# A change to a kernel

A Trainium2 kernel in raw Bass. Each change is traced through the code before it is run; then its result is given, and at the end why.

## The inputs

From the reference program:

~~~python
D_MODEL = 1024
BATCH = 1
SEQ = 1024
DEPTH = 1
HEAD_DIM = 64
D_MIX = D_MODEL
D_ATTN = D_MIX // 2
D_SGU = D_MIX - D_ATTN
N_ATTN_HEADS = D_ATTN // HEAD_DIM
N_SGU_GROUPS = D_SGU // HEAD_DIM
SGU_GROUP_DIM = D_SGU // N_SGU_GROUPS
D_IN_PROJ = 3 * D_ATTN + 2 * D_SGU
DILATED_BRANCHES = ((128, 1), (512, 4), (2048, 16))
SGU_CHUNK = 128
D_FF = 4 * D_MODEL
N_REL_BUCKETS = 32
REL_MAX_DISTANCE = 1024
RMS_EPS = 1e-6
LN_EPS = 1e-5
NEG_INF = -1e30
N_HEADS = 8
N_KV_HEADS = 2
ATTN_WIDTH = N_HEADS * HEAD_DIM
CONV_CH = D_MODEL - ATTN_WIDTH
N_IDX_HEADS = 8
IDX_DIM = 64
TOPK_MAX = 256
CONV_K = 31
D_FF_2 = 4 * D_MODEL
ROPE_THETA = 500000.0
Q_BLOCK = 128
EPS = 1e-6
SPLITS = (ATTN_WIDTH, N_KV_HEADS * HEAD_DIM, N_KV_HEADS * HEAD_DIM,
          N_IDX_HEADS * IDX_DIM, IDX_DIM, N_IDX_HEADS, 2 * CONV_CH)
D_IN = ATTN_WIDTH + 4 * N_KV_HEADS * HEAD_DIM // 2 + N_IDX_HEADS * IDX_DIM + IDX_DIM + N_IDX_HEADS + 2 * CONV_CH
_drawn_inputs = setup_inputs
def setup_inputs(seed=0):
    out = dict(first_inputs(seed))
    for name, value in second_inputs(seed + 1).items():
        if name != "x":
            out[name + "_2"] = value
    return out
def setup_inputs(seed=0):
    import zlib
    import numpy as np
    out = dict(_drawn_inputs(seed))
    spreads = {}
    factors = {'sgu_ln_b': 5.699,
     'b_ada_2': 6.038,
     'g_mix_2': 8.0,
     'conv_b_2': 56.694,
     'conv_norm_g_2': 44.689,
     'conv_norm_b_2': 64.0,
     'g_mlp_2': 8.0,
     'g_final_2': 8.408}
    for name, (base, spread) in spreads.items():
        noise = np.random.default_rng([zlib.crc32(name.encode()), seed]).standard_normal(out[name].shape)
        drawn = base * np.exp(spread * noise) if base else spread * noise
        out[name] = __import__('jax').numpy.asarray(drawn.astype(out[name].dtype))
    for name, factor in factors.items():
        out[name] = (out[name] * factor).astype(out[name].dtype)
    return out
~~~

## The kernel

This version passes the check below. Parts that the changes do not touch are left out, as marked.

~~~python
from contextlib import ExitStack
import numpy as np
import concourse.bass as bass
from concourse import mybir
F32 = mybir.dt.float32
F32R = mybir.dt.float32r
U32 = mybir.dt.uint32
U8 = mybir.dt.uint8
I32 = mybir.dt.int32
ACT = mybir.ActivationFunctionType
ALU = mybir.AluOpType
AX = mybir.AxisListType
P = 128
S = 1024
# ... lines 15 to 17 left out
NT = S // P
DH = 64
HEADS = 8
ATT = HEADS * DH
D_FF = 4 * D
GROUPS = D_FF // D
TOPK = 256
TOPK_TILE = TOPK // P
CONV_K = 31
PAD = 32
LEAD = PAD - (CONV_K - 1)
PHASES = 4
# ... lines 30 to 42 left out
IN2, N_IN2 = FFN1 + 16 * GROUPS, 19
OUT2 = IN2 + N_IN2
FFN2 = OUT2 + 8
FF_PARTS, FF_TILES = 8, 4
# ... lines 47 to 67 left out
A_WLO = A_WHI + 8192
A_XT = A_WLO + 8192
A_XH = A_XT + 32768
# ... lines 71 to 105 left out
    for part in range(FF_PARTS):
# ... lines 107 to 132 left out
    last = {unit[:2]: at for at, unit in enumerate(FF_UNITS)}
    return sorted(last, key=lambda slab: last[slab])
# ... lines 135 to 138 left out
    def __init__(self, sem, n=0):
        self.sem, self.n = sem, n
# ... lines 141 to 143 left out
    def wait(self, eng, by=0):
# ... lines 145 to 147 left out
def build(nc, slabs, ada, xT, vecs, lnrow, sgu_wT, rel_bias, positions, consts, hot, outT, dbg=None):
    ctx = ExitStack()
    def at(name, shape, off, dt=F32):
        return nc.alloc_sbuf_tensor_at(name, shape, dt, offset=off)
    def sem(name):
        return ctx.enter_context(nc.semaphore(name))
# ... lines 154 to 211 left out
    TILE = [at(f"TILE{b}", [P, S], A_R + 57344 + 4096 * b) for b in range(3)]
# ... lines 213 to 228 left out
    QI = at("QI", [P, 4, S], o); YC = at("YC", [P, 4, S], o); o += 16384
    KI = at("KI", [P, S], o); o += 4096
    SC = at("SC", [P, N_SCORE], o); o += 4 * N_SCORE
# ... lines 232 to 235 left out
    T2 = [at(f"T2_{b}", [P, S], o + 4096 * b) for b in range(2)]; o += 8192
    T1 = at("T1", [P, S], o); o += 4096
    assert o <= nc.sbuf_usable_end
    ANG = [at(f"ANG{b}", [P, S], A_XH + 4096 * b) for b in range(2)]
    TURN, ROUND = at("TURN", [P, S], A_XH + 8192), at("ROUND", [P, S], A_XH + 12288)
    POSI = at("POSI", [P, S], A_XH + 16384, I32)
    M2 = [at(f"M2_{r}", [P, 4, S], A_XH + 16384 * r, F32R) for r in range(2)]
    KS2 = [at(f"KS2_{r}", [P, S], A_COS + 4096 * r, F32R) for r in range(2)]
    KL2 = [at(f"KL2_{r}", [P, S], at_r, F32R) for r, at_r in enumerate((A_COS + 8192, A_XL + 24576))]
    XP = [at(f"XP{b}", [P, PHASES, N_BLOCK], A_COS + 12288 + 4224 * b) for b in range(2)]
    assert A_COS + 12288 + 2 * 4224 <= nc.sbuf_usable_end
    WT = [at("WT0", [P, 4, PHASES, PHASES * BLOCKS], A_R + 38400), at("WT1", [P, 4, PHASES, PHASES * BLOCKS], A_XL + 28672)]
    BAND = [at(f"BAND{b}", [P, PHASES * BLOCKS, CB], at_b) for b, at_b in enumerate((A_R + 24576, A_R + 29184, A_R + 33792, A_WHI, A_WLO))]
    VO2 = [at(f"VO2_{r}", [P, NT, P], at_r) for r, at_r in enumerate((A_R + 40960, A_R + 20480))]
# ... lines 250 to 258 left out
    o = A_XT
    CU = at("CU", [P, 4, S + PAD], o); o += 16 * (S + PAD)
    by_phase = lambda t: t.rearrange("p (n q) -> p q n", q=PHASES)
    CUQ = CU[:, :, :].rearrange("p j (q n) -> p j q n", q=PHASES)
    LEAD_N = PAD // PHASES
    SIG = at("SIG", [P, S], o); A_SIG = o; o += 4096
    JUNK = at("JUNK", [P, 2, S], o, U8); JUNK2 = at("JUNK2", [P, S], o, mybir.dt.bfloat16); o += 2 * S
    DGM_LAST = [at(f"DGM_LAST{b}", [P, 4, P], o + 4096 * b, F32R) for b in range(2)]
    TK1 = at("TK1", [P, S], o); o += 4096
    TK2 = at("TK2", [P, S], o); o += 4096
# ... lines 269 to 274 stand in the diff
    TP = [nc.alloc_psum_tensor(f"TP{b}", [P, 2, HALF], F32) for b in range(2)]
    x_spill = nc.dram_tensor("x_spill", [D, S], F32, kind="Internal").ap()
    tab_spill = nc.dram_tensor("tab_spill", [HEADS * N_TABLE], F32, kind="Internal").ap()
    tiled = lambda t: t.rearrange("(k p) t -> p k t", p=P)
    xT_v, spill_v, out_v = tiled(xT), tiled(x_spill), tiled(outT)
    RB = small("RB", 8)
    var = small("var", NT)
# ... lines 282 to 292 left out
    wi = small("wi", NT * 8)
    NQ = NT - TOPK_TILE
# ... lines 295 to 308 left out
    psum_free = [sem(f"psum_free{b}") for b in range(2)]
# ... lines 310 to 341 left out
    dve_seq, act_seq, pool_seq = sem("dve_seq"), sem("act_seq"), sem("pool_seq")
    xre_loaded = [sem(f"xre_loaded{b}") for b in range(4)]
    xt_ready = sem("xt_ready")
    spilled, x_back = sem("spilled"), sem("x_back")
    usq_ready, u_hi, u_split = sem("usq_ready"), sem("u_hi"), sem("u_split")
    ada_loaded = [sem(f"ada_loaded{b}") for b in range(2)]
    ada_prod, ada_red, mod_col, mod_ready = sem("ada_prod"), sem("ada_red"), sem("mod_col"), sem("mod_ready")
    silc_ready = sem("silc_ready")
# ... lines 350 to 356 stand in the diff
    conv_ready, conv_mean, conv_centred = sem("conv_ready"), sem("conv_mean"), sem("conv_centred")
    cand_ready, act_counted = sem("cand_ready"), sem("act_counted")
    unit_done, unit_hi, unit_lo, sums_made = sem("unit_done"), sem("unit_hi"), sem("unit_lo"), sem("sums_made")
    relued, squared, op_hi, op_lo, op_made = sem("relued"), sem("squared"), sem("op_hi"), sem("op_lo"), sem("op_made")
    bank_read, part_copied, part_added = sem("bank_read"), sem("part_copied"), sem("part_added")
    cleared, out_stored, mask01 = sem("cleared"), sem("out_stored"), sem("mask01")
    def V(name, k=0):
# ... lines 364 to 366 left out
    Gf, TPf = [flat(t) for t in G], [flat(t) for t in TP]
    UNITS2 = [(i, r) for i in range(NT) for r in ((0, 1) if i < NT - 1 else (1, 0))]
    STEPS = [(u, c) for u, (i, r) in enumerate(UNITS2) for c in range(i + 1)]
    last_step = [max(n for n, (v, _) in enumerate(STEPS) if v == u) for u in range(len(UNITS2))]
    MIN_AHEAD = 2
    def least_by(n):
        u, c = STEPS[n]
        ahead, length = u + MIN_AHEAD, UNITS2[u][0] + 1
        if ahead % 2 == 0 and UNITS2[u][0] + 1 >= TOPK_TILE:
# ... lines 376 to 384 left out
    PE_TILES = 3
    PE_GROUPS = PHASES * PE_TILES
# ... lines 387 to 401 left out
    def halves(h):
        a, b = slice(0, DH), slice(DH, P)
        return (b, a) if h % 2 else (a, b)
# ... lines 405 to 412 left out
    def far_keys(back, tile):
        c, a = divmod(tile, 2)
        first = S - 1 - c - 4 * (P * a + P - 1)
# ... lines 416 to 450 left out
    assert [u for u in range(len(UNITS2)) if last_step[u] + PV_BEHIND >= len(STEPS)] == [LAST2]
# ... lines 452 to 480 left out
    def _(sp):
# ... lines 482 to 500 left out
        def to_phases(j):
            sp.wait_ge(glu_ready, j + 1)
            sp.wait_ge(pool_seq, 3)
            sp.wait_ge(roped, 10)
            if j > 1:
                sp.wait_ge(conv_out, OUT_OF_TILE * (j - 1))
            for q in range(PHASES):
                for g in range(PHASES):
                    sp.dma_start(XP[j % 2][CB * q:CB * (q + 1), g, :], CUQ[CB * g:CB * (g + 1), j, q, :]).then_inc(phases_ready, 16)
# ... lines 510 to 533 left out
        for s in range(1, len(FF_SLABS)):
            kind, n = FF_SLABS[s]
            b = (FFN2 + s) % 2
            part, at_n = divmod(n, FF_TILES)
            first = FFN2 + 16 * (part // 2)
# ... lines 539 to 544 left out
            else:
                cols = slice(HALF * (part % 2), HALF * (part % 2 + 1))
                sp.dma_start(raw[b][:, :].rearrange("p (a n) -> p a n", a=2),
                             slabs[first + 8 + at_n:first + 8 + at_n + 5:4, :, cols].rearrange("a p n -> p a n")).then_inc(raw_loaded[b], 16)
        sp.wait_ge(out_stored, 16 * KT_N)
    @block.gpsimd
    def _(pool):
        pseq = Tally(pool_seq)
# ... lines 553 to 556 left out
        pool.dma_start(tab_spill.rearrange("(h n) -> h n", h=HEADS), TAB[0:HEADS, :]).then_inc(tab_stored, 16)
# ... lines 558 to 576 left out
        for b in range(2):
            other = halves(b)[1]
            one = ones[other, :].unsqueeze(1).broadcast_to([DH, NT, P])
            for t in (KLO, QHR):
                pool.tensor_tensor(t[b][other, :].rearrange("p (t c) -> p t c", c=P), one, one, ALU.subtract).then_inc(zeros_set, 1)
# ... lines 582 to 586 left out
        def low_parts(h):
            own, other = halves(h)
# ... lines 589 to 595 left out
            pool.tensor_tensor(in_class(QHL[h % 2][other, :]), by_class(QT[own, h // 2, :]),
                               in_class(QHL[h % 2][own, :].bitcast(F32)), ALU.subtract).then_inc(lows_ready, 1)
            pool.wait_ge(operands_ready, 4 * h + 2)
            pool.wait_ge(lows_ready, 2 * h + 1)
            pool.tensor_tensor(KLO[h % 2][own, ::-1], KT[own, h // 2, :], KH[h % 2][own, ::-1].bitcast(F32),
                               ALU.subtract).then_inc(lows_ready, 1)
            pool.wait_ge(lows_ready, 2 * h + 2)
        def scale_head(h):
            own = halves(h)[0]
            pool.wait_ge(inverse_ready, h + 1)
            pool.wait_ge(values_ready, min(h + 3, HEADS))
            if h:
                pool.wait_ge(att_scaled, h)
            pool.tensor_tensor(ATTN[h // 2][own, :], OL[h % 2][own, :], ATTN[h // 2][own, :], ALU.mult).then_inc(att_scaled, 1)
        def head_values(h):
# ... lines 611 to 614 left out
            pool.tensor_copy(VONE[h % 2][:, :, h % 2 * DH:(h % 2 + 1) * DH],
                             VV[:, :, h * DH:(h + 1) * DH]).then_inc(values_ready, 1)
# ... lines 617 to 619 left out
        for b in range(2):
            head_values(b)
            pool.memset(VONE[b][:, :, (1 - b) * DH:(2 - b) * DH], 1.0).then_inc(ones_set, 1)
# ... lines 623 to 653 left out
        pool.dma_start(spill_v, XT[:, :, :]).then_inc(spilled, 16)
# ... lines 655 to 669 left out
        pool.wait_ge(slab_done, 1 + IN2 - 8)
# ... lines 671 to 678 left out
            pool.wait_ge(ada_loaded[b], 16 * 24)
            pool.tensor_tensor(ADA[b][:, :, :], ADA[b][:, :, :],
                               silc[:, :].unsqueeze(2).broadcast_to([P, KT_N, P]), ALU.mult).then_inc(ada_prod, 1)
        pool.wait_ge(spilled, 16)
        pool.wait_ge(slab_done, 1 + IN2)
        residual_tiles(spill_v)
        pool.wait_ge(xt_ready, 2 * KT_N)
# ... lines 686 to 705 stand in the diff
        pool.memset(WT[0][:, :, :, :], 0.0).then_inc(wt_zero, 1)
        pool.wait_ge(wt_zero, 1)
        for q in range(PHASES):
            for g in range(PHASES):
                first = PHASES + 1 - q
                w = vecs[CB * g:CB * (g + 1), VCOL["conv_w"]:VCOL["conv_w"] + 4 * CONV_K].rearrange("p (j k) -> p j k", j=4)
                pool.dma_start(WT[0][CB * q:CB * (q + 1), :, g, first:first + CONV_K], w).then_inc(wt_ready, 16)
        def scale_unit(u):
# ... lines 714 to 716 left out
            for odd in range(2):
                if u or odd:
                    pool.wait_ge(att2_scaled, 2 * u + odd)
                by_head = lambda t: t[0:DH, :].rearrange("p (j q) -> p j q", j=4)[:, odd::2, :]
                own = slice(odd * DH, (odd + 1) * DH)
                pool.tensor_tensor(QT2[own, 2 * r:2 * r + 2, i * P:(i + 1) * P], by_head(OL2[u % 2]), by_head(INV[u % 2]),
# ... lines 723 to 730 left out
        pool.wait_ge(phases_ready, PHASES_OF_TILE * PE_TILES)
# ... lines 732 to 735 left out
        def weight_sums(pair):
# ... lines 737 to 742 left out
            pool.tensor_tensor(out[:, 0:2, :], quarter[:, 2, :].unsqueeze(1).broadcast_to([P, 2, UNIT_COLS]), quarter[:, 0:4:3, :],
                               ALU.subtract).then_inc(sums_made, 1)
            pool.wait_ge(sums_made, 3 * pair + 1)
            pool.tensor_tensor(out[:, 2, :], quarter[:, 3, :], out[:, 0, :], ALU.subtract).then_inc(sums_made, 1)
            pool.wait_ge(sums_made, 3 * pair + 2)
            pool.tensor_tensor(out[:, 3, :], quarter[:, 1, :], out[:, 2, :], ALU.subtract).then_inc(sums_made, 1)
        def add_part(pair):
# ... lines 750 to 752 left out
            pool.tensor_tensor(XT[:, m, 0:HALF], XT[:, m, 0:HALF], PART[:, :], ALU.add).then_inc(part_added, 1)
# ... lines 754 to 766 left out
    def _(act):
# ... lines 768 to 771 left out
        def hi(g, b, h):
# ... lines 773 to 775 left out
            if isinstance(g, int) and g >= FFN2:
                first = 4 * (g - FFN2)
                act.activation(RH[:, first:first + 4, :].rearrange("p r n -> p (r n)"), raw[b][:, :], ACT.Copy).then_inc(hi_ready, 1)
            else:
                act.activation(whi[b][:, :, :].rearrange("p k n -> p (k n)"), raw[b][:, :], ACT.Copy).then_inc(hi_ready, 1)
        def hi_next(g, b, h):
            hi(g + 1, 1 - b, h + (1 if b else 0))
        def square(k, src, wait, sq=SQ):
# ... lines 784 to 804 left out
        for q in range(PHASES):
            of_q = slice(CB * q, CB * (q + 1))
            act.activation(eye[of_q, :], ident[of_q, of_q], ACT.Copy).then_inc(eye_ready, 1)
            for g in range(PHASES):
                act.activation(phase_b[of_q, 4 * g:4 * g + 4], vec[CB * g:CB * (g + 1), VCOL["conv_b"]:VCOL["conv_b"] + 4],
                               ACT.Copy).then_inc(eye_ready, 1)
        act.activation(silc[:, :], vec[:, VCOL["c"]:VCOL["c"] + 8], ACT.Silu).then_inc(silc_ready, 1)
        def to_qk(dst, scale, off):
            def body(m, g, b, h):
                hi_next(g, b, h)
                act.wait_ge(slab_done, g + 2)
                act.activation(dst[:, bass.ds(m + (-off), 1), :].rearrange("p a t -> p (a t)")
                               if not isinstance(m, int) else dst[:, m - off, :],
                               Gf[b], ACT.Copy, scale=scale).then_inc(psum_free[b], 1)
            return body
        def to_tt(func, n0):
            def body(m, g, b, h):
# ... lines 822 to 828 left out
                act.activation(TT[b][:, :], Gf[b], func).then_inc(psum_free[b], 1)
# ... lines 830 to 832 left out
        for m in range(4):
# ... lines 834 to 836 left out
            act.activation(QT[:, m, :], Gf[g % 2], ACT.Copy, scale=DH ** -0.5).then_inc(psum_free[g % 2], 1)
# ... lines 838 to 840 left out
        for j in range(4):
# ... lines 842 to 846 left out
            act.activation(TT[g % 2][:, ::-1], Gf[g % 2], ACT.Copy).then_inc(psum_free[g % 2], 1)
        def round_pair(m):
# ... lines 849 to 854 left out
            act.activation(KR[m % 2][:, :], KT[:, m, :], ACT.Copy).then_inc(rounded, 1)
            act.activation(QR[m % 2][:, :].rearrange("p (t c) -> p t c", c=P)[:, :, ::-1],
                           QT[:, m, :].rearrange("p (t c) -> p t c", c=P), ACT.Copy, scale=-1.0).then_inc(rounded, 1)
        def operand(h, k):
            own, other = halves(h)
# ... lines 860 to 866 left out
            elif k < 3:
                act.activation(KH[h % 2][(own, other)[k - 1], ::-1], KT[own, h // 2, :], ACT.Copy).then_inc(operands_ready, 1)
            else:
                act.wait_ge(operands_ready, 4 * h + 1)
                act.activation(QHR[h % 2][own, :], QHL[h % 2][own, :].bitcast(F32), ACT.Copy).then_inc(operands_ready, 1)
# ... lines 872 to 874 left out
        def guard_row(h):
# ... lines 876 to 878 left out
            act.activation(ROW8[h % 2][0:NT, :].rearrange("i (c v) -> i c v", c=4),
                           TP[0][0:NT, 0, 0:P].rearrange("i (v c) -> i c v", c=4), ACT.Copy).then_inc(row_made, 1)
        def sums_copy(h):
# ... lines 882 to 884 left out
            for b in range(2):
                act.activation(OL[h % 2][:, b * HALF:(b + 1) * HALF], TP[1][:, b, :], ACT.Copy).then_inc(sums_out, 1)
        def inverse(h):
            own, other = halves(h)
            act.wait_ge(sums_out, 2 * h + 2)
            act.activation(OL[h % 2][other, :], OL[h % 2][other, :], ACT.Ln).then_inc(act_seq, 1)
# ... lines 891 to 894 left out
            act.activation(ATTN[h // 2][own, :], OL[h % 2][other, :], ACT.Exp, scale=-1.0).then_inc(inverse_ready, 1)
        def dilated_attention():
# ... lines 897 to 900 left out
            for n in range(NT * HEADS):
# ... lines 902 to 906 left out
                if n == NT * (HEADS - 1) + 1:
                    act.wait_ge(st_ready, NT * (HEADS - 1))
# ... lines 909 to 919 left out
            act.wait_ge(st_ready, NT * HEADS)
# ... lines 921 to 923 left out
        def attended(k):
            act.wait_ge(guard_scores, 6 * NT)
            act.wait_ge(att_scaled, 2 * k + 2)
            act.activation(XH[:, k, :], ATTN[k], ACT.Copy).then_inc(x_hi, 1)
        def turned_hi(k0, n, base):
            for k in range(n):
                act.wait_ge(turned, base + k + 1)
                act.activation(XH[:, k0 + k, :], TPf[(base + k) % 2], ACT.Copy).then_inc(x_hi, 1)
# ... lines 932 to 936 left out
        for k in range(2, 4):
            act.wait_ge(st_ready, NT * HEADS)
# ... lines 939 to 949 left out
        for k in range(KT_N):
            act.wait_ge(xt_ready, k + 1)
            act.activation(XH[:, k, :], XT[:, k, :], ACT.Identity, scale=V("g_pre_ffn", k), bias=0.0).then_inc(x_hi, 1)
            t_sqi.inc(act.activation(ACC[:, k, :], XT[:, k, :], ACT.Square))
        def first_slab(m):
# ... lines 955 to 957 left out
            act.activation(HF[m][:, :], Gf[g % 2], ACT.Relu).then_inc(psum_free[g % 2], 1)
# ... lines 959 to 962 left out
        def ffn(g0, which):
            def group(grp, last=False):
                for m in range(16):
# ... lines 966 to 972 left out
                    if m < 8:
                        u = grp * 8 + (32 * which + m)
                        if which == 0:
                            if start and m < 4:
                                act.wait_ge(first_scaled, m + 1)
                            else:
                                act.wait_ge(psum_free[b], grp * 8 + (g // 2 + 2))
                            act.activation(RELU[:, :], RELU[:, :], ACT.Square).then_inc(usq_ready, 1)
                        else:
                            act.wait_ge(slab_done, grp * 16 + (g + 2))
                            act.wait_ge(usq_ready, u + 1)
                            act.activation(RELU[:, :], Gf[b], ACT.Relu).then_inc(psum_free[b], 1)
                        act.wait_ge(usq_ready, u + 2)
                        act.activation(UH[:, m, :], (USQ if which else RELU)[:, :], ACT.Copy).then_inc(u_hi, 1)
# ... lines 987 to 994 left out
            if which == 0:
                hi_next(IN2, IN2 % 2, IN2 // 2)
# ... lines 997 to 999 left out
        act.wait_ge(slab_done, 1 + IN2)
# ... lines 1001 to 1013 left out
        def step(m, func=ACT.Copy, scale=1.0, dst=None, waits=()):
            g = IN2 + m
            if m == 0:
                hi(g + 2, g % 2, g // 2 + 1)
            act.wait_ge(slab_done, g + 2)
            for s, v in waits:
                act.wait_ge(s, v)
            by_q = dst is not None and len(dst.shape) == 3
# ... lines 1022 to 1039 stand in the diff
            for _ in range(bits):
                t_bit.wait(act, 1)
                for n in ACT_TILES:
                    w = P * (TOPK_TILE + n + 1)
                    if t_counted.n >= 2:
                        act.wait_ge(act_counted, t_counted.n - 1)
                    t_counted.inc(act.activation((TK1, TK2)[t_counted.n % 2][:, 0:w],
                                                 SC[:, score_at(TOPK_TILE + n):score_at(TOPK_TILE + n + 1)], ACT.Sign,
                                                 scale=-1.0, bias=cand[:, n:n + 1].bitcast(F32),
                                                 accum_out=cnt[:, n:n + 1]))
        def conv_result(n):
            j, g = divmod(n, PHASES)
            act.wait_ge(conv_used, (n | 1) + 1)
            out = (Gf[1] if j else TPf[1])[:, g * S // PHASES:(g + 1) * S // PHASES]
# ... lines 1054 to 1056 left out
        columns = lambda part: slice(part * EARLY, (part + 1) * EARLY)
        def query_high(r, cols):
            own = halves(r)[0]
            act.activation(M2[r][own, :, cols], QT2[own, :, cols], ACT.Copy).then_inc(stack_hi, 1)
        count_signs(bits_beside[4])
        for m in range(5, N_IN2):
            if m < S_CONV:
                step(m, dst=T2[m % 2][:, :], scale=-DH ** -0.5 if m < S_K else 1.0, waits=[(roped, m - 1)])
            else:
                j, gate = divmod(m - S_CONV, 2)
                if gate:
                    step(m, dst=SIG[:, :].rearrange("p (q n) -> p q n", q=PHASES) if j < PE_TILES else SIG[:, :], func=ACT.Sigmoid, waits=[(glu_ready, j)] if j else [])
# ... lines 1069 to 1071 left out
            if m == 17:
                act.wait_ge(roped, 10)
                for r in range(2):
                    for at_p in halves(r):
                        act.activation(KS2[r][at_p, :], KT2[halves(r)[0], :], ACT.Copy).then_inc(stack_hi, 1)
                act.activation(UNIT[:, :], ident, ACT.Copy).then_inc(consts_ready, 1)
                act.activation(MINUS[:, :], ones, ACT.Copy, scale=-1.0).then_inc(consts_ready, 1)
# ... lines 1079 to 1081 left out
        act.wait_ge(mask01, 2)
        act.wait_ge(glu_ready, 4)
        act.activation(MASKR[:, :], MASK01[:, :], ACT.Copy).then_inc(consts_ready, 1)
# ... lines 1085 to 1093 left out
        def sums_out2(u):
# ... lines 1095 to 1097 left out
            act.activation(OL2[u % 2][:, :], TP[1][:, u % 2, :], ACT.Copy).then_inc(sums2_out, 1)
        def sums_inverse(u):
            sums_out2(u)
            act.wait_ge(sums2_out, u + 1)
            act.activation(OL2[u % 2][DH:P, :], OL2[u % 2][DH:P, :], ACT.Ln).then_inc(act_seq, 1)
            aseq.n += 1
            aseq.wait(act)
            act.activation(INV[u % 2][0:DH, :], OL2[u % 2][DH:P, :], ACT.Exp, scale=-1.0).then_inc(inverse2_ready, 1)
        def shift(u):
# ... lines 1107 to 1111 left out
            for j in range(4):
                act.activation(diagonal(u)[:, j, :], ident, ACT.Copy, scale=least_col[:, 4 * u + j:4 * u + j + 1]).then_inc(shift_ready, 1)
# ... lines 1114 to 1118 left out
        for n in range(len(STEPS)):
# ... lines 1120 to 1122 left out
            act.activation(PT2[n % 4][:, :], G[0][:, n % 2, :], ACT.Exp, scale=-1.0).then_inc(p2_ready, 1)
# ... lines 1124 to 1147 left out
        for j in range(4):
# ... lines 1149 to 1155 left out
            act.activation(XH[:, 4 + j, :].rearrange("p (n q) -> p n q", q=PHASES), in_time(HC[j % 2][:, :]), ACT.Copy).then_inc(x_hi, 1)
# ... lines 1157 to 1159 left out
        for k in range(4):
            act.activation(XH[:, k, :], QT2[:, k, :], ACT.Copy).then_inc(x_hi, 1)
# ... lines 1162 to 1165 left out
        def unit_high(r):
# ... lines 1167 to 1174 left out
            act.activation(RH[:, r % RING, :], unit_source(unit), ACT.Copy).then_inc(unit_hi, 1)
        def tile_out(n):
# ... lines 1177 to 1180 left out
            act.activation(out, Gf[(FFN2 + n) % 2], ACT.Relu).then_inc(relued, 1)
            act.wait_ge(relued, n + 1)
            act.activation(out, out, ACT.Square).then_inc(squared, 1)
        def operand_high(n, stage):
            part, sub = n // FF_TILES, n % FF_TILES // 2
            out = TILE[n % 3][:, :]
            if n % 2 == 0 and stage == 0:
                act.wait_ge(squared, n + 1)
                if part:
                    act.wait_ge(unit_done, UNIT_AT[(PAIR, FF_TILES * part - 1, 6)] + 1)
                act.activation(UOH[:, A11_, sub, :], out[:, 0:HALF], ACT.Copy).then_inc(op_hi, 1)
            elif n % 2 == 0 and stage == 1:
                act.wait_ge(op_made, 3 * (n // 2) + 1)
                act.activation(UOH[:, DOWN_, sub, :], out[:, 0:HALF], ACT.Copy).then_inc(op_hi, 1)
# ... lines 1195 to 1233 left out
    def _(pe):
# ... lines 1235 to 1249 left out
        def product_pair(g, xh, xl, fresh, base, order=range(KT_N)):
# ... lines 1251 to 1361 left out
        def turn_mixed(src, n, base, xbase, between=None):
# ... lines 1363 to 1370 left out
        def guard(p):
            h, i = divmod(p, NT)
            own = halves(h)[0]
# ... lines 1374 to 1498 left out
        for n in range(3):
            pe.wait_ge(odd_ready, n + 1)
            columns(SQ[1], TP[1], n == 0, False).then_inc(odd_used, 1)
            fill(12, IN2)
# ... lines 1503 to 1506 left out
        fill(10, IN2)
        norm_spread()
        fill(14, IN2)
        def swap_pairs(m):
            g = IN2 + m
            pe.wait_ge(psum_free[g % 2], g // 2 + 2)
            if m:
                pe.wait_ge(roped, m)
            for half in range(2):
                last = pe.matmul(TP[0][:, half, :], swap, T2[m % 2][:, half * HALF:(half + 1) * HALF],
                                 start=True, stop=True)
            last.then_inc(swapped, 1)
        for m in range(5):
            g = IN2 + m
            if m == 0:
                product_pair(IN2, XH, XL, x_split, 24)
            elif m > 1:
                product(g, g % 2, g // 2, XH, XL)
            if m:
                swap_pairs(m - 1)
            if m == 1:
                for t in range(NT):
                    last = pe.transpose(TP[1][:, 0, t * 8:t * 8 + 8], T2[0][DH:DH + 8, t * P:(t + 1) * P],
                                        ident[DH:DH + 8, DH:DH + 8])
# ... lines 1531 to 1551 stand in the diff
                pe.wait_ge(band_ready, n + 1)
                pe.wait_ge(phases_ready, PHASES_OF_TILE * (j + 1))
                if n == PHASES:
                    pe.wait_ge(psum_free[(IN2 + 17) % 2], (IN2 + 17) // 2 + 2)
                if j > 1:
                    pe.wait_ge(conv_evicted, (n - PHASES | 1) + 1)
            out = (Gf[1] if j else TPf[1])[:, g * S // PHASES:(g + 1) * S // PHASES]
# ... lines 1559 to 1562 left out
        for m in range(5, 19):
            g = IN2 + m
# ... lines 1565 to 1572 left out
            if m == 11:
                pe.wait_ge(psum_free[(g - 1) % 2], (g - 1) // 2 + 2)
                for t in range(NT):
                    last = pe.transpose(TP[1][:, t // 4, (t % 4) * P:(t % 4 + 1) * P], T2[0][:, t * P:(t + 1) * P], ident)
                last.then_inc(v2_turned, 1)
        def least(p):
# ... lines 1579 to 1586 left out
            for c in range(0, i + 1, 4):
                cw = min(4, i + 1 - c) * P
# ... lines 1589 to 1617 left out
        def conv_means():
            pe.wait_ge(conv_out, OUT_OF_TILE * PE_TILES)
# ... lines 1620 to 1626 left out
        def sparse_attention():
            pe.wait_ge(roped, 10)
# ... lines 1629 to 1662 left out
        def up_unit(n, v):
            b, r = (FFN2 + n) % 2, RING_AT[(UP, n, v)]
            if n < 2 and v == 0:
                pe.wait_ge(lo_ready, FFN2 + n + 1)
                pe.wait_ge(psum_free[b], (FFN2 + n) // 2 + 1)
# ... lines 1668 to 1706 left out
    def _(dve):
# ... lines 1708 to 1795 left out
        norm(D, RMS_EPS, first=KT_N, ahead=lambda: (lo(0, 0), lo(1, 1)))
# ... lines 1797 to 1854 left out
        def turned_lo(k0, n, base, xbase, between=None):
# ... lines 1856 to 1898 left out
        dve.wait_ge(pt_used, NT * HEADS)
        for k in range(4):
            dve.wait_ge(x_hi, 12 + k + 1)
            if k == 2:
                dve.wait_ge(att_scaled, HEADS)
            dve.tensor_tensor(XL[:, k, :], ATTN[k], XH[:, k, :].bitcast(F32), ALU.subtract).then_inc(x_split, 1)
        for m in range(8):
# ... lines 1906 to 1910 left out
            dve.tensor_copy(ACC[:, m, :], Gf[g % 2]).then_inc(psum_free[g % 2], 1)
        norm(D, RMS_EPS, first=7, between=lambda: lo(FFN1 + 1, (FFN1 + 1) % 2), last_on_pe=True)
        def low_scaled(k):
            dve.wait_ge(x_hi, 16 + k + 1)
            dve.scalar_tensor_tensor(out=XL[:, k, :], in0=XT[:, k, :], scalar=V("g_pre_ffn", k),
                                     in1=XH[:, k, :].bitcast(F32), op0=ALU.mult, op1=ALU.subtract).then_inc(x_split, 1)
        residual(ACC, lambda k: V("g_post_mix", k), 0, low_scaled)
        t_sq.wait(dve, 2)
        dve.tensor_tensor(SSQ[:, :], ACC[:, 0, :], ACC[:, 1, :], ALU.add).then_inc(sq_used, 2)
# ... lines 1920 to 1926 left out
        norm(D, RMS_EPS, first=KT_N, between=lambda: lo(FFN1 + 3, (FFN1 + 1) % 2))
# ... lines 1928 to 1950 left out
        def ffn(g0, which, scale):
            def group(grp, first=False, last=False):
                for m in range(16):
# ... lines 1954 to 1961 left out
                    if which == 0 and (m < 8 or m % 2):
# ... lines 1963 to 1965 left out
                        dve.tensor_reduce(RED[a % 2][:, :], ADA[a % 2][:, :, :].rearrange("p k n -> p n k"), AX.X,
                                          ALU.add).then_inc(ada_red, 1)
                    if m < 8:
                        u = grp * 8 + (32 * which + m)
                        if which == 0 and first and m < 4:
                            dve.wait_ge(psum_free[b], g // 2 + 2)
# ... lines 1972 to 1974 left out
                        elif which == 0:
# ... lines 1976 to 1979 left out
                            dve.scalar_tensor_tensor(out=RELU[:, :], in0=Gf[b], scalar=0.0, in1=RBS[:, :], op0=ALU.max,
                                                     op1=ALU.mult).then_inc(psum_free[b], 1)
                        else:
                            dve.wait_ge(psum_free[b], grp * 8 + (g // 2 + 2))
# ... lines 1984 to 1988 left out
                        dve.tensor_tensor(UL[:, m, :], (USQ if which else RELU)[:, :], UH[:, m, :].bitcast(F32),
                                          ALU.subtract).then_inc(u_split, 1)
                    else:
# ... lines 1992 to 1994 left out
                        if first:
                            if m == 8:
                                dve.wait_ge(spilled, 16)
# ... lines 1998 to 2001 left out
                        ins.then_inc(psum_free[b], 1)
# ... lines 2003 to 2010 left out
        seq(dve.tensor_tensor(mod[:, :], TP[1][:, 1, 0:48], vec[:, VCOL["b_ada"]:VCOL["b_ada"] + 48], ALU.add))
        for r, name in enumerate(("g_mix", "g_mlp")):
            last = dve.scalar_tensor_tensor(out=scl[:, 8 * r:8 * r + 8], in0=mod[:, 24 * r + 8:24 * r + 16], scalar=1.0,
                                            in1=vec[:, VCOL[name]:VCOL[name] + 8], op0=ALU.add, op1=ALU.mult)
        last.then_inc(mod_ready, 1)
        norm(D, RMS_EPS, KT_N, SQF, SSQF, first=7, between=lambda: lo(IN2 + 1, (IN2 + 1) % 2), last_on_pe=True)
        def add_even(k):
            if k % 2 == 0:
# ... lines 2019 to 2021 left out
                else:
                    dve.wait_ge(even_used, k // 2)
                    dve.tensor_tensor(SSQ[:, :], SSQ[:, :], SQ[0][:, :], ALU.add).then_inc(even_used, 1)
        residual(XT, lambda k: V("g_post_ffn", k), 2, add_even)
        norm(D, RMS_EPS, first=KT_N, summed=(odd_used, 4))
        dve.wait_ge(mod_ready, 1)
        split_norm(lambda k: scl[:, k:k + 1], lambda k: mod[:, k:k + 1], 24)
        def rope(m, dst):
# ... lines 2030 to 2032 left out
            dve.tensor_tensor(T1[:, :], T2[m % 2][:, :], COS[:, :], ALU.mult)
            seq(dve.tensor_tensor(dst, TPf[0], SIN[:, :], ALU.mult))
            dve.tensor_tensor(dst, dst, T1[:, :], ALU.add).then_inc(roped, 1)
        for m in range(1, 5):
            lo(IN2 + m + 1, (IN2 + m + 1) % 2)
            rope(m - 1, KI[:, :] if m == 1 else QI[:, m - 2, :])
            if m == 1:
                dve.wait_ge(wi_turned, 1)
# ... lines 2041 to 2059 stand in the diff
            for r, n in enumerate(which):
                if r >= 2:
                    dve.wait_ge(dve_seq, d.n - 1)
                _, i, sc = tiles[n]
                d.inc(dve.tensor_scalar(JUNK[:, r % 2, 0:P * (i + 1)], sc, level(n), None, op, ALU.add,
                                        accum_out=cnt[:, n:n + 1]))
            d.wait(dve)
        def select_sign():
            dve.wait_ge(idx_masked, NQ)
            count(range(NQ), ALU.is_ge, lambda n: 0.0)
            seq(dve.tensor_scalar(sgn[:, :], cnt[:, :], float(TOPK), None, ALU.is_ge))
            for n, i, sc in tiles:
                below = P * (i + 1) - TOPK + 1
                last = dve.tensor_scalar(need[:, n:n + 1], sgn[:, n:n + 1], float(TOPK - below), float(below),
                                         ALU.mult, ALU.add)
            seq(last)
            for n, i, sc in tiles:
                k = 2 if n in ACT_TILES else 1
                dve.tensor_scalar(most[:, n:n + 1], need[:, n:n + 1], -float(k), float(P * (i + 1) + k - 1),
                                  ALU.mult, ALU.add)
            dve.memset(mag[:, :], 0)
            seq(dve.tensor_scalar(sgn[:, :], sgn[:, :], 2.0, -1.0, ALU.mult, ALU.add))
            for n, i, sc in tiles:
                last = dve.tensor_scalar(sc, sc, sgn[:, n:n + 1], None, ALU.mult)
# ... lines 2084 to 2100 left out
        def select_mask(i):
            n = i - TOPK_TILE
            sc = SC[:, score_at(i):score_at(i + 1)]
# ... lines 2104 to 2114 left out
            dve.scalar_tensor_tensor(out=MK[i % 2][:, 0:w], in0=out_of, scalar=BIG, in1=equal, op0=ALU.mult,
                                     op1=ALU.subtract).then_inc(masks_made, 1)
            dve.wait_ge(masks_made, i - TOPK_TILE + 1)
        def key_low(r, cols=slice(0, S)):
            own = halves(r)[0]
# ... lines 2120 to 2122 left out
            for at_p in halves(r):
                dve.tensor_tensor(KL2[r][at_p, cols], KT2[own, cols], KS2[r][own, cols].bitcast(F32), ALU.subtract).then_inc(stack_lo, 1)
        EARLY = 2 * P
        columns = lambda part: slice(part * EARLY, (part + 1) * EARLY)
        def query_low(r, cols):
            own, other = halves(r)
            dve.wait_ge(stack_hi, 4 + 2 * (cols.start // EARLY) + r + 1)
            dve.tensor_tensor(M2[r][other, :, cols], QT2[own, :, cols], M2[r][own, :, cols].bitcast(F32), ALU.subtract).then_inc(stack_lo, 1)
# ... lines 2131 to 2145 left out
        for _ in range(bits_beside[4]):
            select_bit(bits.pop(0))
        for m in range(5, 19):
# ... lines 2149 to 2152 left out
            if m == 16:
                dve.wait_ge(v2_turned, 1)
                for r in range(2):
                    dve.tensor_copy(VO2[r][:, :, 0:DH], TPf[1].rearrange("p (t c) -> p t c", t=NT)[:, :, r * DH:(r + 1) * DH]).then_inc(v2_ready, 1)
            if m == 18:
                key_low(0)
            if m >= 13 and m % 2 == 1:
                j = (m - 13) // 2
                g = IN2 + m - 1
                dve.wait_ge(psum_free[g % 2], g // 2 + 2)
                dve.tensor_tensor(CUQ[:, j, :, LEAD_N:], CUQ[:, j, :, LEAD_N:], SIG[:, :].rearrange("p (q n) -> p q n", q=PHASES), ALU.mult).then_inc(glu_ready, 1)
# ... lines 2164 to 2170 left out
        dve.wait_ge(psum_free[g % 2], g // 2 + 2)
        dve.tensor_tensor(CU[:, 3, PAD:PAD + S], CU[:, 3, PAD:PAD + S], SIG[:, :], ALU.mult).then_inc(glu_ready, 1)
# ... lines 2173 to 2178 left out
        def least_taken_by(p):
            i = UNITS2[p // 4][0]
            if p == 0:
                dve.wait_ge(mask01, 2)
# ... lines 2183 to 2186 left out
            dve.tensor_tensor_reduce(out=JUNK2[:, 0:(i + 1) * P], in0=least_out(p), in1=bias, scale=1.0, scalar=HIGHEST,
                                     op0=ALU.add, op1=ALU.min, accum_out=least_col[:, p:p + 1]).then_inc(least_taken, 1)
        dve.wait_ge(glu_ready, 4)
        dve.wait_ge(pool_seq, 3)
# ... lines 2191 to 2245 left out
        norm(ATT, RMS_EPS, 4, SQ2, SSQ2, first=4, stat=G[1])
# ... lines 2247 to 2270 left out
        norm(D, RMS_EPS, first=7, between=lambda: lo(FFN2 + 1, (FFN2 + 1) % 2), last_on_pe=True)
# ... lines 2272 to 2289 left out
        def operand_low(n, stage):
            part, sub = n // FF_TILES, n % FF_TILES // 2
            lows, made = 5 * (n // 2), 3 * (n // 2)
            own, left = TILE[n % 3][:, :], TILE[(n - 1) % 3][:, :]
# ... lines 2294 to 2328 left out
        norm(D, RMS_EPS, KT_N, SQF, SSQF, first=6, last_on_pe=True)
# ... lines 2330 to 2345 left out
    one, pair = P, DH
# ... lines 2347 to 2369 left out
    for base in range(0, P, DH):
# ... lines 2371 to 2394 left out
~~~

## The check

Each version is built for the chip and then run in the instruction-level simulator with its race detector on. The run must end, and the outputs must be finite and agree with the reference within bounds. A version can fail by a data race, a semaphore race, a deadlock, NaN or inf, wrong values, a read of memory that it has not written, or a refusal by the build. The simulator fills memory that was never written with NaN and refuses most reads of bytes that still belong to an earlier tile. The race detector takes semaphore waits and drains, with what follows from them, as order. Queue order serves between TensorE's matmuls and transposes, except in the row-tile case below; on another engine it does not order a compute instruction's write after an earlier compute instruction's read, whatever the distance. It also counts as data races, when nothing orders them, two engines on one PSUM bank and 32-partition quadrant, reads included; two matmuls from different row tiles of one tiling mode into one bank and quadrant; and two Pool instructions in which different Q7 cores both read or both write the same 16 partitions, the cores being counted from each operand's start partition. A wait on an engine's compute instruction covers its earlier compute instructions. Most reads of SBUF or PSUM bytes last written under another tensor's name are refused, padding included.

## Change 1, to the kernel above

~~~diff
--- before.py
+++ after.py
@@ -269,6 +269,13 @@
     UNIT = at("UNIT", [P, P], o, F32R); o += 512
     MINUS = at("MINUS", [P, P], o, F32R); o += 512
     assert o <= A_XH
+    N_IDX = S - TOPK
+    IQ = at("IQ", [P, HEADS, N_IDX], A_XT, F32R)
+    IK = [at(f"IK{r}", [P, S], A_XT + 4 * HEADS * N_IDX + 4096 * r, F32R) for r in range(2)]
+    assert A_XT + 4 * HEADS * N_IDX + 8192 <= A_XH
+    IDX_ORDER = [(i, h) for first in (0, 4) for i in (TOPK_TILE, TOPK_TILE + 1) for h in range(first, first + 4)]
+    IDX_ORDER += [(i, h) for i in range(TOPK_TILE + 2, NT) for h in range(HEADS)]
+    idx_end = {i: max(n for n, (tile, _) in enumerate(IDX_ORDER) if tile == i) + 1 for i in range(TOPK_TILE, NT)}
     MASKR = at("MASKR", [P, 3 * P], A_SIG, F32R)
     MK = [at(f"MK{b}", [P, S], at_b, F32R) for b, at_b in enumerate((A_R + 16384, A_SIG))]
     G = [nc.alloc_psum_tensor(f"G{b}", [P, 2, HALF], F32) for b in range(2)]
@@ -350,7 +357,7 @@
     pos_loaded, angle_ready, rope_ready = sem("pos_loaded"), sem("angle_ready"), sem("rope_ready")
     swapped, roped = sem("swapped"), sem("roped")
     raw_copied = sem("raw_copied")
-    ki_doubled, wi_turned, wi_ready = sem("ki_doubled"), sem("wi_turned"), sem("wi_ready")
+    idx_high, idx_low, wi_turned, wi_ready = sem("idx_high"), sem("idx_low"), sem("wi_turned"), sem("wi_ready")
     idx_scores, idx_relu, idx_added, idx_masked = sem("idx_scores"), sem("idx_relu"), sem("idx_added"), sem("idx_masked")
     v2_turned, v2_ready = sem("v2_turned"), sem("v2_ready")
     cu_raw, sig_ready, glu_ready = sem("cu_raw"), sem("sig_ready"), sem("glu_ready")
@@ -686,20 +693,30 @@
         pool.dma_start(spill_v, XT[:, :, :]).then_inc(spilled, 16)
         pool.wait_ge(x_split, 32)
         pool.wait_ge(spilled, 32)
-        pool.memset(CUQ[:, 0:PE_TILES, :, 0:LEAD_N], 0.0).then_inc(pool_seq, 1); pseq.n += 1
-        pool.memset(CU[:, PE_TILES:4, 0:PAD], 0.0).then_inc(pool_seq, 1); pseq.n += 1
         pool.memset(MASK01[:, :], 0.0).then_inc(pool_seq, 1); pseq.n += 1
         pseq.wait(pool)
         for c in (0, 2):
             pool.affine_select(out=MASK01[:, c * P:(c + 1) * P], in_=MASK01[:, c * P:(c + 1) * P], compare_op=ALU.is_ge,
                                fill=-FAR, base=0, pattern=[[-1, P]], channel_multiplier=1).then_inc(mask01, 1)
-        pool.wait_ge(roped, 1)
-        pool.dma_start(KI[DH:P, :], KI[0:DH, :]).then_inc(ki_doubled, 16)
+        pool.wait_ge(mask01, 2)
+        pool.wait_ge(idx_high, 2)
+        for at_n, at_p in enumerate(halves(0)):
+            if at_n:
+                pool.wait_ge(idx_low, at_n)
+            pool.tensor_tensor(IK[1][at_p, :], KI[0:DH, :], IK[0][0:DH, :].bitcast(F32), ALU.subtract).then_inc(idx_low, 1)
+        for h in range(HEADS):
+            own, other = halves(h)
+            pool.wait_ge(idx_low, 2 + h)
+            pool.wait_ge(idx_high, 2 + h + 1)
+            pool.tensor_tensor(IQ[other, h, :], QI[own, h // 2, TOPK:S], IQ[own, h, :].bitcast(F32), ALU.subtract).then_inc(idx_low, 1)
+        pool.wait_ge(idx_low, 2 + HEADS)
         for n, i in enumerate(range(TOPK_TILE, NT)):
-            pool.wait_ge(idx_added, HEADS * (n + 1))
+            pool.wait_ge(idx_added, idx_end[i])
             c = score_at(i) + P * i
             pool.affine_select(out=SC[:, c:c + P], in_=SC[:, c:c + P], compare_op=ALU.is_ge,
                                fill=LOWEST, base=0, pattern=[[-1, P]], channel_multiplier=1).then_inc(idx_masked, 1)
+        pool.memset(CUQ[:, 0:PE_TILES, :, 0:LEAD_N], 0.0).then_inc(pool_seq, 1); pseq.n += 1
+        pool.memset(CU[:, PE_TILES:4, 0:PAD], 0.0).then_inc(pool_seq, 1); pseq.n += 1
         pool.wait_ge(idx_scores, HEADS * NQ)
         for r in range(2):
             pool.memset(VO2[r][:, :, DH:P], 1.0).then_inc(ones2_set, 1)
@@ -1022,18 +1039,28 @@
             act.activation(dst, by_phase(Gf[g % 2]) if by_q else Gf[g % 2], func, scale=scale).then_inc(psum_free[g % 2], 1)
             if 0 < m < N_IN2 - 2:
                 hi(g + 2, g % 2, g // 2 + 1)
+        def index_queries(j):
+            act.wait_ge(roped, j + 2)
+            for h in (2 * j, 2 * j + 1):
+                own = halves(h)[0]
+                act.activation(IQ[own, h, :], QI[own, j, TOPK:S], ACT.Copy).then_inc(idx_high, 1)
         N_ROPED = 10
         for m in range(5):
             step(m, dst=T2[m % 2][:, :], waits=([(roped, m - 1)] if m >= 2 else []) + ([(wi_turned, 1)] if m == 2 else []))
-        n = 0
-        for i in range(TOPK_TILE, NT):
-            for h in range(HEADS):
-                act.wait_ge(idx_scores, n + 1)
-                if n >= 2:
-                    act.wait_ge(idx_added, n - 1)
-                act.activation(T2[n % 2][:, 0:P * (i + 1)], Gf[n % 2][:, 0:P * (i + 1)], ACT.Relu,
-                               scale=DH ** -0.5).then_inc(idx_relu, 1)
-                n += 1
+            if m == 2:
+                act.wait_ge(spilled, 32)
+                for at_p in halves(0):
+                    act.activation(IK[0][at_p, :], KI[0:DH, :], ACT.Copy).then_inc(idx_high, 1)
+            if m > 2:
+                index_queries(m - 3)
+        index_queries(2)
+        index_queries(3)
+        for n, (i, h) in enumerate(IDX_ORDER):
+            act.wait_ge(idx_scores, n + 1)
+            if n >= 2:
+                act.wait_ge(idx_added, n - 1)
+            act.activation(T2[n % 2][:, 0:P * (i + 1)], Gf[n % 2][:, 0:P * (i + 1)], ACT.Relu,
+                           scale=DH ** -0.5).then_inc(idx_relu, 1)
         act.wait_ge(idx_added, HEADS * NQ)
         t_bit, t_counted = Tally(cand_ready), Tally(act_counted)
         def count_signs(bits):
@@ -1531,21 +1558,19 @@
                 last.then_inc(wi_turned, 1)
         swap_pairs(4)
         idle_products(16, 0)
-        pe.wait_ge(roped, 5)
-        pe.wait_ge(ki_doubled, 16)
-        n = 0
-        for i in range(TOPK_TILE, NT):
-            for h in range(HEADS):
-                at_p = slice((h % 2) * DH, (h % 2 + 1) * DH)
-                if n >= 2:
-                    pe.wait_ge(idx_relu, n - 1)
-                for c in range(0, i + 1, 4):
-                    cw = min(4, i + 1 - c) * P
-                    last = pe.matmul(G[n % 2][:, c // 4, 0:cw], QI[at_p, h // 2, i * P:(i + 1) * P],
-                                     KI[at_p, c * P:c * P + cw], start=True, stop=True)
-                last.then_inc(idx_scores, 1)
-                n += 1
-        pe.wait_ge(idx_relu, n)
+        for n, (i, h) in enumerate(IDX_ORDER):
+            pe.wait_ge(idx_low, 2 + h + 1)
+            if n < 2:
+                pe.wait_ge(psum_free[n % 2], (IN2 + 4 - n % 2) // 2 + 2)
+            else:
+                pe.wait_ge(idx_relu, n - 1)
+            for c in range(0, i + 1, 4):
+                cw = min(4, i + 1 - c) * P
+                for part in range(2):
+                    last = pe.matmul(G[n % 2][:, c // 4, 0:cw], IQ[:, h, (i - TOPK_TILE) * P:(i - TOPK_TILE + 1) * P],
+                                     IK[part][:, c * P:c * P + cw], start=(part == 0), stop=(part == 1))
+            last.then_inc(idx_scores, 1)
+        pe.wait_ge(idx_relu, len(IDX_ORDER))
         def conv_product(n, block):
             j, g = divmod(n, PHASES)
             if block == 0:
@@ -2041,19 +2066,16 @@
                 seq(dve.tensor_scalar(wi[:, :], TP[1][:, 0, 0:8 * NT], float(np.float32(HEADS ** -0.5)), None, ALU.mult))
         rope(4, QI[:, 3, :])
         lo(IN2 + 6, (IN2 + 6) % 2)
-        n = 0
-        for i in range(TOPK_TILE, NT):
+        for n, (i, h) in enumerate(IDX_ORDER):
             sc = SC[:, score_at(i):score_at(i + 1)]
-            for h in range(HEADS):
-                w = wi[:, 8 * i + h:8 * i + h + 1]
-                dve.wait_ge(idx_relu, n + 1)
-                r = T2[n % 2][:, 0:P * (i + 1)]
-                if h == 0:
-                    dve.tensor_scalar(sc, r, w, None, ALU.mult).then_inc(idx_added, 1)
-                else:
-                    dve.wait_ge(idx_added, n)
-                    dve.scalar_tensor_tensor(out=sc, in0=r, scalar=w, in1=sc, op0=ALU.mult, op1=ALU.add).then_inc(idx_added, 1)
-                n += 1
+            w = wi[:, 8 * i + h:8 * i + h + 1]
+            dve.wait_ge(idx_relu, n + 1)
+            r = T2[n % 2][:, 0:P * (i + 1)]
+            if h == 0:
+                dve.tensor_scalar(sc, r, w, None, ALU.mult).then_inc(idx_added, 1)
+            else:
+                dve.wait_ge(idx_added, n)
+                dve.scalar_tensor_tensor(out=sc, in0=r, scalar=w, in1=sc, op0=ALU.mult, op1=ALU.add).then_inc(idx_added, 1)
         tiles = [(n, i, SC[:, score_at(i):score_at(i + 1)]) for n, i in enumerate(range(TOPK_TILE, NT))]
         t_bit, t_counted = Tally(cand_ready), Tally(act_counted)
         def count(which, op, level):
~~~

### Trace

1. Hunks in order.
- Layout: new F32R tensors `IQ` [128, 8, 768] at A_XT (24576 B) and `IK[0..1]` behind it (8192 B), over XT, CU, SIG, JUNK, TK1, TK2, UNIT, MINUS. New `IDX_ORDER`, `idx_end`.
- Semaphores: `ki_doubled` replaced by `idx_high`, `idx_low`.
- Pool: the `KI` doubling DMA and its `roped` wait go; ten subtracts into `IK[1]` and `IQ` are added; `wait_ge(mask01, 2)` is added; the CU pad memsets move behind the `SC` masking loop.
- ScalarE: ten copies into `IK[0]` and `IQ`; the Relu loop follows `IDX_ORDER`.
- TensorE: the waits on `roped` 5 and `ki_doubled` go; two accumulating 128-row matmuls per chunk into `G[n % 2]`; new `psum_free` wait for n < 2.
- VectorE: same loop, new order.

2. Space. 4·8·768 + 8192 = 32768, and `A_XH = A_XT + 32768`, so the assert holds with equality. Semaphores grow by one.

3. Counts. `IDX_ORDER`: n 0–3 = (2, 0..3), 4–7 = (3, 0..3), 8–11 = (2, 4..7), 12–15 = (3, 4..7), then tiles 4..7, total 16 + 32 = 48 = `HEADS * NQ` = 8·6. `idx_end` = {2: 12, 3: 16, 4: 24, 5: 32, 6: 40, 7: 48}. Each tile still begins with h = 0, which overwrites `sc`; other trips wait `idx_added >= n`, the previous trip. Pool masks tile 2 after count 12, when its last add (n = 11) is complete; n 12–15 write tile 3's columns of `SC` only.

4. `idx_high` and `idx_low`. ScalarE increments: `IK[0]` halves give 1, 2; head h gives 3 + h. Pool waits 2 for `IK[0]`, and `2 + h + 1` for head h. Pool increments: `IK[1]` gives 1, 2; head h gives 3 + h; each subtract waits for the one before it. TensorE waits `idx_low >= 3 + h`: h = 0 needs 3, h = 7 needs 10, the total. One engine increments each semaphore. The TensorE wait covers both `IK` parts and both halves of `IQ[:, h]`, so all 128 partitions are written under those names before the matmul.

5. Are `KI` and `QI` complete when read? The `IK[0]` copies follow `step(2)`, which waits `(roped, 1)`: `rope(0, KI)`. `index_queries(j)` waits `roped >= j + 2`, which is `rope(j + 1, QI[:, j])`; j = 3 needs 5, the last of the five. Pool inherits both through `idx_high`.

6. Can the new waits cycle? `index_queries(0)` after `step(3)` needs roped 2. `rope(1)` follows `swap_pairs(1)`, which needs `step(1)` and roped 1; before it stands `lo(IN2+3)`, fed by `hi` in `step(1)`. `index_queries(1)` after `step(4)` needs roped 3: `rope(2)` follows `lo(IN2+4)` (`hi` in `step(2)`) and `swap_pairs(2)`, issued after `product(IN2+3)`. `index_queries(2)` and (3) need `lo(IN2+5)` and `swap_pairs(4)`, supplied by `step(3)` and `step(4)`. `lo(IN2+6)` takes its `hi` from `step(4)`, issued before them. All are supplied earlier in ScalarE's stream, so no cycle forms.

7. Overwriting XT. ScalarE waits `spilled >= 32` before its first write; Pool waits `spilled` 32 and `x_split` 32. Is ScalarE's write also after the VectorE reads of XT in `split_norm`? `step` waits `slab_done` for a product built from XH and XL behind `x_split` 24.., and the spill DMA read is closed by `spilled`. The later CU and SIG writes in `step(m >= S_CONV)` come after `act.wait_ge(idx_added, HEADS * NQ)`, which follows every matmul that reads `IQ` and `IK`. TK1 and TK2 likewise; JUNK follows `idx_masked`. The moved memsets follow `wait_ge(idx_added, 48)`, the last trip of the masking loop. `pool_seq` still reaches 3 only after both memsets: MASK01 gives 1, the memsets 2 and 3.

8. PSUM `G`. The `psum_free` values: `step(m)` makes `psum_free[g % 2]` reach g // 2 + 2, as `swap_pairs` uses it. For n = 0 the wait is on `psum_free[0]` at (IN2 + 4) // 2 + 2, n = 1 on `psum_free[1]` at (IN2 + 3) // 2 + 2. With IN2 even these are exactly `step(4)` and `step(3)`. `swap_pairs(4)` has already waited for `step(4)`, which covers earlier ScalarE reads. FFN1 is left out, so IN2's parity is not shown. For n >= 2, `idx_relu >= n - 1` frees the bank. Part 0 has `start`, part 1 accumulates on the same columns; tile 7 uses c = 0 and 4, banks 0 and 1, cw 512.

9. Values. With q = qh + ql on partitions own and other, part 0 gives (qh + ql)·kh, part 1 gives (qh + ql)·kl, both `IK` parts holding the key on both halves. The sum is q·k. Column index: `IQ` starts at token 256, tile i at (i − 2)·128; i = 7 gives 640:768. Correct.

10. Legality of the Pool subtracts. Both inputs start on the same partition (`KI[0:DH]` with `IK[0][0:DH]`; `QI[own]` with `IQ[own]`), the output on another. `low_parts` has that form, with an F32R-style output on `other`. All operands are SBUF. The Trainium skill does not say that a shifted output is refused; the printed lines give no refusal.

11. Q7 cores between neighbouring Pool instructions. The Trainium skill, GPSIMD Engine Reference, states that consecutive Pool instructions are no barrier between cores. The check counts cores from each operand's start partition.
- First `IK[1]` subtract against the MASK01 selects: closed by `wait_ge(mask01, 2)`.
- Second against first: `idx_low >= 1`. Head h against its predecessor: `idx_low >= 2 + h`.
- Masking loop against the subtracts: `idx_low >= 10`. The selects span 128 partitions from 0 on disjoint `SC` columns, cores matching.
- Memsets after the selects: 128 partitions from 0, same core per partition, different tensors. The two memsets write disjoint j slices.

12. Is anything lost with `pseq.wait(pool)` now ahead of the memsets? Readers of the pad: `to_phases` and VectorE wait `pool_seq >= 3`. The CU data writes by ScalarE go to columns from `LEAD_N` or `PAD` on, disjoint bytes from the pads. A later Pool reader of CU would lie in lines left out. Later `pseq.n` totals are unchanged.

13. ScalarE neighbours. The copies write disjoint partitions or head slices of `IK[0]` and `IQ`; Pool writes `IQ[other, h]` while ScalarE writes `IQ[.., h + 1]`, different columns. `T2[0]` at n = 0 was last read by `rope(4)` and `swap_pairs(4)`: `index_queries(3)` waits roped 5 ahead of the Relu loop, which replaces the dropped `pe.wait_ge(roped, 5)`. VectorE may run `rope` on `QI[:, j + 1]` while Pool reads `QI[:, j]`: other columns. `rope(0)` writes all of `KI` before roped 1.

14. Weighing. No fault follows from the printed lines. The riskiest new access is the memset of the CU pads over `IQ`, closed by `pool.wait_ge(idx_added, idx_end[i])` at 48; next is ScalarE's first write over XT, closed by `act.wait_ge(spilled, 32)` and the `slab_done` wait. Residual risk lies in the changed rounding of scores near the top-256 threshold and in lines left out. The forecast is a pass.

Verdict before the run: it passes the check (chance of passing: 72 in 100).

### Result

The version passed the check.

## Why change 1 passed

A near version failed with a data race:

~~~text
RaceCondition: Serialization hazard (Pool instruction with Q7 core 4 writing SBUF partitions 64-79 then Pool instruction with Q7 core 0 writing SBUF partitions 64-79): the earlier instruction is Pool instruction #218 and engine Pool is only synchronized with Pool instructions through #215 when the current instruction issues; two Q7 cores both reading, or both writing, the same 16 SBUF partitions at the same time can corrupt data and hang the Pool engine (seen on trn2 hardware). Make the Pool engine wait for the earlier instruction's completion before it issues the current one.
Earlier instruction:
[cut]
~~~

From that version to this one:

~~~diff
--- before.py
+++ after.py
@@ -699,11 +699,16 @@
             pool.affine_select(out=MASK01[:, c * P:(c + 1) * P], in_=MASK01[:, c * P:(c + 1) * P], compare_op=ALU.is_ge,
                                fill=-FAR, base=0, pattern=[[-1, P]], channel_multiplier=1).then_inc(mask01, 1)
+        pool.wait_ge(mask01, 2)
         pool.wait_ge(idx_high, 2)
-        for at_p in halves(0):
+        for at_n, at_p in enumerate(halves(0)):
+            if at_n:
+                pool.wait_ge(idx_low, at_n)
             pool.tensor_tensor(IK[1][at_p, :], KI[0:DH, :], IK[0][0:DH, :].bitcast(F32), ALU.subtract).then_inc(idx_low, 1)
         for h in range(HEADS):
             own, other = halves(h)
+            pool.wait_ge(idx_low, 2 + h)
             pool.wait_ge(idx_high, 2 + h + 1)
             pool.tensor_tensor(IQ[other, h, :], QI[own, h // 2, TOPK:S], IQ[own, h, :].bitcast(F32), ALU.subtract).then_inc(idx_low, 1)
+        pool.wait_ge(idx_low, 2 + HEADS)
         for n, i in enumerate(range(TOPK_TILE, NT)):
             pool.wait_ge(idx_added, idx_end[i])
~~~

The weakest place is the run of ten new Pool subtracts. Each writes 64 partitions starting at 0 or at 64. The message and the check count Q7 cores from the operand's start partition. A write that starts at partition 64 therefore puts core 0 on partitions 64-79, while a 128-partition instruction from 0 puts core 4 there. The Trainium skill, GPSIMD Engine Reference, states that consecutive Pool instructions are no barrier between cores.

The near version's message shows this pair: core 4 writing 64-79, then core 0 writing 64-79. It gives only #218 and #215. The likely pair is a MASK01 `affine_select` (likely 128 partitions from 0; its shape is left out) followed by the subtract into `IK[1][64:128]`. `pool.wait_ge(idx_high, 2)` orders ScalarE's copies and what ScalarE had waited for, not the MASK01 selects. The rule goes by partitions, so different tensors do not help.

In the passing version `pool.wait_ge(mask01, 2)` closes that pair. `wait_ge(idx_low, at_n)` and `wait_ge(idx_low, 2 + h)` serialise the subtracts, whose outputs start at 0, 64, 64, 0 and alternate from there. `wait_ge(idx_low, 2 + HEADS)`, at 10, precedes the full-width `SC` selects. Which of the three `idx_low` waits is needed alone: not run.

The earlier kernel had a DMA on `KI` at this place and no shifted Pool write there. The message reports the hazard as seen on trn2; this version on a chip is not run.

The trace in hindsight. Step 11 decided it: it counted cores from the start partition and named the four waits that the near version lacks. Step 10 is false in one detail: the first `IK[1]` subtract writes partitions 0-63, where its inputs start, so only the other nine outputs start on another partition. Step 14 ranked the CU pad memsets as the riskiest access; the near run points to the shifted Pool subtracts instead. Step 8 left IN2's parity open, step 12 rested on left-out readers of CU, and step 10 found no rule on a shifted output. Step 7's `slab_done` chain passes through `split_norm` and `product`, which are left out. The pass settles these for the build and the simulator, along with the top-256 rounding doubt for these inputs.

To carry over. When a change adds Pool compute instructions whose operands start at a partition other than 0, count the Q7 cores from each operand's start. Check that a completion wait or an explicit drain separates each from any Pool instruction before or after it in which another core also reads, or also writes, the same 16 partitions (both read or both write), even in a different tensor.
